# A change to a kernel

A Trainium2 kernel in Tile. Each change is traced through the code before it is run; then its result is given, and at the end why.

## The inputs

From the reference program:

~~~python
D_MODEL = 1024
BATCH = 1
SEQ = 1024
DEPTH = 2
GRID_W = 64
CTX_LEN = 256
EPS = 1e-6
MLA_HEADS = 8
MLA_NOPE = 64
MLA_ROPE = 32
MLA_V = 64
MLA_Q_RANK = 384
MLA_KV_RANK = 256
MLA_SCALE = (MLA_NOPE + MLA_ROPE) ** -0.5
ROPE_BASE = 10000.0
Q_BLOCK = 128
CM_CHUNK = 128
CM_GROUPS = 4
CM_GROUP_DIM = 128
CM_WIDTH = CM_GROUPS * CM_GROUP_DIM
GLA_HEADS = 4
GLA_DK = 128
GLA_DV = 256
GLA_GATE_RANK = 16
GLA_TAU = 16.0
GLA_CHUNK = 64
D_FF = 4 * D_MODEL
E_Q = MLA_Q_RANK
E_KV = E_Q + MLA_KV_RANK
E_R = E_KV + MLA_ROPE
E_U = E_R + CM_WIDTH
EVEN_IN = E_U + CM_WIDTH
EVEN_MIX = MLA_HEADS * MLA_V + CM_WIDTH
O_K = GLA_HEADS * GLA_DK
O_V = O_K + GLA_HEADS * GLA_DV
O_ZF = O_V + GLA_GATE_RANK
O_ZB = O_ZF + GLA_GATE_RANK
O_Q = O_ZB + GLA_HEADS * GLA_DK
ODD_MIX = GLA_HEADS * GLA_DV
ODD_IN = O_Q + ODD_MIX
N_EVEN = (DEPTH + 1) // 2
N_ODD = DEPTH // 2
kernel_name = "hybrid_mla_chunkmlp_gla_dit"
F32 = jnp.float32
_first_inputs = setup_inputs
~~~

The reference program's inputs, by name, type and shape:

~~~text
x: float32 [1, 1024, 1024]
c: float32 [1, 1024]
ctx: float32 [1, 256, 1024]
c_ctx: float32 [1024]
ada_w: float32 [2, 1024, 6144]
ada_b: float32 [2, 6144]
norm1_g: float32 [2, 1024]
norm2_g: float32 [2, 1024]
mlp_w1: float32 [2, 1024, 4096]
mlp_w2: float32 [2, 4096, 1024]
ev_w_in: float32 [1, 1024, 1696]
ev_q_norm: float32 [1, 384]
ev_w_uq: float32 [1, 384, 768]
ev_kv_norm: float32 [1, 256]
ev_w_ukv: float32 [1, 256, 1024]
ev_cm_norm: float32 [1, 128]
ev_cm_ws: float32 [1, 4, 128, 128]
ev_cm_bs: float32 [1, 4, 128]
ev_w_out: float32 [1, 1024, 1024]
od_w_in: float32 [1, 1024, 3104]
od_w_gf: float32 [1, 16, 512]
od_b_gf: float32 [1, 512]
od_w_gb: float32 [1, 16, 512]
od_b_gb: float32 [1, 512]
od_o_norm: float32 [1, 256]
od_w_out: float32 [1, 1024, 1024]
final_g: float32 [1024]
~~~

## The kernel

This version passes the check below. Parts that the changes do not touch are left out, as marked.

~~~python
from contextlib import ExitStack
import concourse.bass as bass
import concourse.tile as tile
from concourse import mybir
from concourse.masks import make_identity
from concourse._compat import with_exitstack
F32 = mybir.dt.float32
F32R = mybir.dt.float32r
U8 = mybir.dt.uint8
AF = mybir.ActivationFunctionType
ALU = mybir.AluOpType
AX = mybir.AxisListType
P = 128
D = 1024
ND = D // P
SEQ = 1024
CTX = 256
TOK = SEQ + CTX
EPS = 1e-6
TCS = ((0, 512), (512, 512), (1024, 256))
HEADS = 8
MLA_SCALE = 96.0 ** -0.5
NFF = 32
GH = 4
TAU_INV = 1.0 / 16.0
DK_SCALE = 128.0 ** -0.5
# ... lines 27 to 30 left out
V_BGF = V_CM + 1
V_BGB = V_BGF + 4
# ... lines 33 to 44 left out
STEPS = (("A11", "11", "b"), ("A12", "21", "a"), ("S2", "T2", "b"), ("S1", "T1", "c"), ("S3", "T3", "b"),
         ("S4", "22", "c"), ("A22", "T4", "b"))
STEPS2 = STEPS[:5] + (STEPS[6], STEPS[5])
LAST = {"a": "A12", "b": "A22", "c": "S4"}
HID = {"11": (0, 0), "T4": (0, 1), "22": (1, 0), "T2": (1, 1), "T1": (2, 0), "T3": (2, 1), "21": (3, 0), "12": (3, 1)}
READS = {"A11": (0, 0), "A12": (0, 0), "S2": (1, 0), "S1": (1, 1), "S3": (1, 1), "S4": (1, 0), "A22": (0, 1)}
FINAL = {(0, 0): "A12", (0, 1): "A22", (1, 0): "S4", (1, 1): "S3"}
LEAD = 4
class Later:
    def __init__(self):
        self.q = []
    def add(self, delay, fn):
        self.q.append([delay, fn])
    def tick(self):
        for e in self.q:
            e[0] -= 1
        ready = [e for e in self.q if e[0] <= 0]
# ... lines 62 to 90 left out
):
    nc = tc.nc
    uid = [0]
    def nm(s):
        uid[0] += 1
        return f"{s}{uid[0]}"
    cst = ctx.enter_context(tc.tile_pool(name="cst", bufs=1))
    sp = ctx.enter_context(tc.tile_pool(name="slots", bufs=NSLOT))
# ... lines 99 to 101 left out
    raws = ctx.enter_context(tc.tile_pool(name="raws", bufs=3))
# ... lines 103 to 106 left out
    def slot(shape, dt=F32, n="s"):
        return sp.tile([P] + shape, dt, name=nm(n), tag="s")
    def tmp(shape, dt=F32, n="t"):
        return tp.tile([P] + shape, dt, name=nm(n), tag="t")
    def small(w, n="m"):
        return sm.tile([P, w], F32, name=nm(n), tag="m%d" % w)
    def bank(shape, n="b"):
        return banks.tile([P] + shape, F32, name=nm(n), tag="b")
# ... lines 115 to 127 left out
    def split(dst, src, hi=None, lo=None):
        rounded(hi or nc.scalar, dst[0], src)
        (lo or nc.vector).tensor_sub(dst[1], src, f(dst[0]))
    def split_w(raw, n=1024, hi=None, lo=None):
# ... lines 132 to 134 left out
    def load_w(src, n=1024):
        raw = raws.tile([P, n], F32, name=nm("raw"), tag="raw")
        nc.sync.dma_start(raw, src)
        return split_w(raw, n, lo=W.lo)
    class Weights:
# ... lines 140 to 142 left out
        def add(self, *thunks):
            self.todo += thunks
# ... lines 145 to 147 left out
        def take(self, depth=None):
            self.fill(1 + (self.depth if depth is None else depth))
            return self.got.pop(0)
    def mm3(ps, a, b, start, stop, more=False):
        (ah, al), (bh, bl) = a, b
        nc.tensor.matmul(ps, lhsT=ah, rhs=bh, start=start, stop=False, skip_group_check=more)
        nc.tensor.matmul(ps, lhsT=ah, rhs=bl, start=False, stop=False, skip_group_check=more)
        nc.tensor.matmul(ps, lhsT=al, rhs=bh, start=False, stop=stop, skip_group_check=more)
    def gemm_k(outs, h, ks=range(ND), nk=ND):
        for k in ks:
            cs = slice(k * P, (k + 1) * P)
            for ps, (hi, lo) in outs:
                mm3(ps, (hi[:, cs], lo[:, cs]), h[k], k == 0, k == nk - 1)
    def gemm(ps, w, h, nk=ND):
        gemm_k([(ps, w)], h, range(nk), nk)
    def sumsq(acc, xa, n, add=None):
        if acc is None:
            acc = tmp([n], n="acc")
            nc.scalar.activation(acc, xa, AF.Square)
        else:
            sq = tmp([n], n="sq")
            nc.scalar.activation(sq, xa, AF.Square)
            (add or nc.vector).tensor_add(acc, acc, sq)
        return acc
    def rstd_begin(acc, n, dim):
        nb = n // P
        ps = bank([512])[:, :nb]
# ... lines 175 to 185 left out
        ps = bank([512])[:, :n]
        nc.tensor.matmul(ps, lhsT=ones[:, :P], rhs=acc, start=True, stop=True)
# ... lines 188 to 208 left out
    def norm_hi(x, y, ab, d, dst, n):
# ... lines 210 to 213 left out
        def lo():
# ... lines 215 to 219 left out
        tiles = ()
    def load_x(src, t0, n):
        out = Acts()
        out.tiles = []
# ... lines 224 to 263 left out
    def run(gen, n=None):
        for _ in gen:
            if n is not None:
                n -= 1
                if n <= 0:
                    return
# ... lines 270 to 287 left out
    def k_weights(j):
        raw = tmp([256], n="wkr")
# ... lines 290 to 292 left out
    def q_weights(h):
        raw = tmp([384], n="wqr")
# ... lines 295 to 297 left out
    def even_proj():
        later = Later()
        xs = [load_x(xT, *TCS[0]), None, None]
        accs = [None] * 3
# ... lines 302 to 309 left out
        tiles = {}
        raw_u = {}
        def fetch(k):
            tiles[k] = {p: ada_tile(0, p, k) for p in (1, 0)}
            if k % 2 == 0:
                raw_u[k] = slot([1024], n="raw")
                nc.sync.dma_start(raw_u[k], ev_wu[k // 2])
# ... lines 317 to 365 left out
        SP, PE, ACT = mybir.EngineType.SP, mybir.EngineType.PE, mybir.EngineType.Activation
        in_order = ExitStack()
        in_order.enter_context(tc.manual_schedule(engines={SP, PE, ACT}))
# ... lines 369 to 376 left out
        lo = u_norm(0, 0)
# ... lines 378 to 381 left out
        xs[1] = load_x(xT, *TCS[1])
# ... lines 383 to 428 left out
        xs[0] = xs[1] = None
        xs[2] = load_x(xT, *TCS[2])
# ... lines 431 to 436 left out
        def v_block(half, b, wv):
            i, o = divmod(b, 4)
            ps = bank([512])[:, :256]
            bs = slice(o * P, (o + 1) * P)
            for k in range(ND):
                hh, hl = hs[i][k]
                cs = slice((k % 4) * 256, (k % 4) * 256 + 256)
# ... lines 444 to 493 left out
        xs[2] = None
# ... lines 495 to 512 left out
        for w0, nw, g0 in ((7, 2, V_KVN), (4, 3, V_QN)):
            ws = lat_w
            parts = []
            for i, (t0, n) in enumerate(TCS):
# ... lines 517 to 531 left out
                def begin(acc=acc, n=n, nw=nw, begun=begun):
                    begun.append(rstd_begin(acc, n, nw * P))
# ... lines 534 to 556 left out
    def k_rope(ps, i, t0, n):
        t = tmp([n], n="kt")
        if i < 2:
            cs = slot([2, n], n="rope")
# ... lines 561 to 573 left out
    def attention(lat, later, bg, wv, tail):
# ... lines 575 to 577 left out
        for i, (t0, n) in enumerate(TCS):
            pair = []
            for e in range(2):
                t = slot([2, n], F32R, n="K") if n == 512 else kc[:, e]
                rows = slice(64, 128) if e == 0 else slice(0, 64)
# ... lines 583 to 600 left out
        def keys_put(j, e):
            rows = slice(64 * e, 64 * e + 64)
# ... lines 603 to 622 left out
        def values(b):
            i, o = divmod(b, 4)
            bs = slice(o * P, (o + 1) * P)
# ... lines 626 to 647 left out
        class Unit:
# ... lines 649 to 727 left out
            def weigh(self):
# ... lines 729 to 739 left out
                lo = tmp([256], n="avl")
# ... lines 741 to 750 left out
        def side(k):
            h, i, pr = units[k]
            for b in VSIDE[k] if k < len(VSIDE) else ():
                yield lambda b=b: values(b)
# ... lines 755 to 771 left out
        LAG = 2
        steps = {}
        none = iter(())
        for k in range(len(units) + LAG):
# ... lines 776 to 782 left out
            now, old, last = steps.get(k, {}), steps.get(k - 1, {}), steps.pop(k - LAG, {})
# ... lines 784 to 797 left out
    class Norm:
# ... lines 799 to 801 left out
        def begin(self, i):
            self.y[i] = rstd_begin(self.accs[i], self.tcs[i][1], D)
        def end(self, i):
            self.y[i] = rstd_end(self.y[i], True)
            self.d[i] = 0
# ... lines 807 to 814 left out
    def load_mixed(tcs, kts, order, hs, late=(), have=()):
        W.fill(1)
        for i in order:
            fresh = new_acts(ND - len(have), tcs[i][1])
            for k in kts:
                if k not in have:
                    hs[i][k] = fresh.pop(0)
            for k in kts:
                if k not in late and k not in have:
                    load_part(tcs, i, k, hs)
                    yield
    on_chip = set()
    def load_part(tcs, i, k, hs):
        t0, n = tcs[i]
        t = tmp([n], n="cat")
        nc.sync.dma_start(t, cat[k, :, t0:t0 + n])
        split(hs[i][k], t)
        on_chip.add((i, k))
    def out_proj(tcs, kts, gate, xsrc, order, ab, hs, load, bg, rest, held, pace=0, late=(), beside=None):
        xs = [None] * len(tcs)
        W.fill(2)
        if not pace:
            run(load, ND - 2 if beside else None)
        accs = [None] * len(tcs)
        norm = Norm(xs, accs, tcs, ab)
        def fetch():
            for i in order:
                xs[i] = load_x(xsrc, *tcs[i])
        def block(w, d, i):
            n = tcs[i][1]
            ps = bank([512])[:, :n]
            for k in kts:
                ks = slice(k * P, (k + 1) * P)
                if (d, i) == (0, order[0]):
                    if k == held:
                        run(rest)
                        if not beside:
                            run(load)
                        for j in order:
                            for l in late:
                                load_part(tcs, j, l, hs)
                        if pace:
                            fetch()
                    elif pace:
                        while (0, k) not in on_chip:
                            run(load, 1)
                        run(rest, pace)
                mm3(ps, (w[0][:, ks], w[1][:, ks]), hs[i][k], k == kts[0], k == kts[-1])
            x = xs[i][d]
            nc.vector.scalar_tensor_tensor(x, ps, gate[i][:, d:d + 1], x, op0=ALU.mult, op1=ALU.add)
            accs[i] = sumsq(accs[i], x, n)
        if beside:
            ws = []
            for d in range(ND):
                ws.append(W.take())
                if d == 0:
                    fetch()
                block(ws[d], d, order[0])
                if d == 2:
                    run(load)
            hs[order[0]] = None
            for d in range(ND):
                block(ws[d], d, order[1])
                ws[d] = None
                beside(norm, d)
            hs[order[1]] = None
            return norm
        for d in range(ND - 2):
            w = W.take()
            if d == 0 and not pace:
                fetch()
            for i in order:
                block(w, d, i)
                if i in OPI:
                    run(bg, 1)
            w = None
        run(bg)
        ws = [W.take(), W.take()]
        for o, i in enumerate(order):
            for e in range(2):
                block(ws[e], ND - 2 + e, i)
                if o > 0:
                    (norm.end if e else norm.begin)(order[o - 1])
                if o > 1:
                    norm.apply(order[0], 4 * (e + 1))
            hs[i] = None
        return norm
    def first_gemm(norm, order, ws, out, mid):
        last = order[-1]
        for o, i in enumerate(order):
            n = norm.tcs[i][1]
            pss = [bank([512])[:, :n] for _ in ws]
            for k in range(ND):
                norm.apply(i, k + 1)
                if o == 0 and k == 4:
                    norm.begin(last)
                if o == 0 and k == 7:
                    norm.end(last)
                gemm_k(list(zip(pss, ws)), norm.hs[i], [k])
            if o + 1 < len(order):
                norm.apply(order[o + 1], AHEAD[norm.tcs[order[o + 1]][1] < 512])
            if o == 0:
                W.lo = nc.gpsimd
                mid()
                W.lo = nc.vector
            for j, ps in enumerate(pss):
                out(j, i, ps)
        return norm.hs
    def mlp(l, norm, order, gate, bg, ab, parts=None, done=None):
        nch = NFF // 2
        tcs, xs = norm.tcs, norm.xs
        whole = [(i, 0, tcs[i][1]) for i in order]
        parts = parts or whole
        name = lambda p: p[0] if parts is whole else parts.index(p)
        accs = [None] * 3
        after = Norm(xs, accs, tcs, ab)
        if parts is not whole:
            after = Norm([[x[:, p[1]:p[2]] for x in xs[p[0]]] for p in parts], accs,
                         [(0, p[2] - p[1]) for p in parts], ab)
        hs = None
        for c in range(nch):
            hid = [[None] * 2 for _ in tcs]
            hc = {}
            def act(j, i, ps):
                n = tcs[i][1]
                r = tmp([n], n="relu")
# ... lines 941 to 948 left out
                split((t[:, 0], t[:, 1]), r)
                hid[i][j] = (t[:, 0], t[:, 1])
            if c == 0:
                ws = [W.take(0), W.take(0)]
                hs = first_gemm(norm, order, ws, act, lambda: W.fill(2))
                ws = None
            else:
                for j in range(2):
                    w = W.take()
                    for i in order:
                        ps = bank([512])[:, :tcs[i][1]]
# ... lines 960 to 964 left out
            wb = [W.take(1), W.take(1)]
            last = c == nch - 1
            for o, p in enumerate(parts if last else whole):
                i, lo, hi = p
                n = hi - lo
                key = name(p) if last else None
                before = name(parts[o - 1]) if last and o else None
                for d in range(ND):
                    ps = bank([512])[:, :n]
                    ds = slice(d * P, (d + 1) * P)
                    for j in range(2):
                        mm3(ps, (wb[j][0][:, ds], wb[j][1][:, ds]), [h[:, lo:hi] for h in hid[i][j]], j == 0, j == 1)
                    x = xs[i][d][:, lo:hi]
                    nc.vector.scalar_tensor_tensor(x, ps, gate[i][:, d:d + 1], x, op0=ALU.mult, op1=ALU.add)
                    if last:
                        accs[key] = sumsq(accs[key], x, n, nc.gpsimd if d < 4 else nc.vector)
                        if o > 0 and d == 4:
                            after.begin(before)
                        if o > 0 and d == 7:
                            after.end(before)
                        if o > 1:
                            if done:
                                done(after, 0, d)
                            else:
                                after.apply(order[0], d + 1)
                if o == 0:
                    W.fill(2)
                run(bg, 2)
        run(bg)
        return after
    class FastMlp:
        NP, GP = NFF // 2, 4
        def __init__(self, l, lead):
            self.l, self.lead = l, lead
            self.B = {c: [None] * 4 for c in COMBOS}
            self.ts, self.hids = {}, {}
            self.raw, self.sums, self.ops = {}, {}, {}
        def operand(self, c, j):
            t = slot([2, 512], F32R, n="B")
            self.B[c][j] = (t[:, 0], t[:, 1])
            return self.B[c][j]
        def scaled(self, i, k):
            j, e = k % 4, k // 4
            if (i, j) not in self.ts:
                self.ts[i, j] = slot([2, 512], n="t")
            a = self.norm.ab[0][0]
            nc.vector.scalar_tensor_tensor(self.ts[i, j][:, e], self.xs[i][k], a[:, k:k + 1], self.norm.y[i],
                                           op0=ALU.mult, op1=ALU.mult)
        def shifted(self, c, k):
            b = self.norm.ab[0][1][:, k:k + 1]
            t = self.ts[int(c[1]) - 1, k % 4][:, k // 4]
            hi, lo = self.operand(c, k % 4)
            nc.scalar.activation(hi, t, AF.Identity, bias=b)
            nc.vector.scalar_tensor_tensor(lo, t, b, f(hi), op0=ALU.add, op1=ALU.subtract)
        def half(self, k):
            self.scaled(0, k)
            self.shifted(("11", "21")[k // 4], k)
        def spill(self, i):
            t0, n = TCS[i]
            for j, t in enumerate(self.xs[i].tiles):
                nc.sync.dma_start(xsp[2 * j:2 * j + 2, :, t0:t0 + n].rearrange("d p t -> p d t"), t)
        def combine(self, c, j):
            b2 = self.norm.ab[0][1][:, j + 4:j + 5]
            (t11, t21), (t12, t22) = [[self.ts[i, j][:, e] for e in range(2)] for i in range(2)]
            v = nc.vector
            if c == "T1":
                self.T[j] = tmp([512], n="T")
                v.tensor_sub(self.T[j], t12, t11)
                split(self.operand(c, j), self.T[j])
            elif c == "T2":
                v.scalar_tensor_tensor(t11, t22, b2, self.T.pop(j), op0=ALU.add, op1=ALU.subtract)
                split(self.operand(c, j), t11)
            elif c == "T3":
                v.scalar_tensor_tensor(t12, t22, self.db[:, j:j + 1], t12, op0=ALU.add, op1=ALU.subtract)
                split(self.operand(c, j), t12)
            else:
                v.scalar_tensor_tensor(t21, t21, b2, t11, op0=ALU.add, op1=ALU.subtract)
                split(self.operand(c, j), t21)
                del self.ts[0, j], self.ts[1, j]
        def beside(self, norm, d):
            if d == 1:
                self.norm, self.xs = norm, norm.xs
                norm.begin(0)
                b = norm.ab[0][1]
                self.db = small(4, n="db")
                nc.vector.tensor_sub(self.db, b[:, 4:8], b[:, 0:4])
            elif d == 2:
                norm.end(0)
            elif 3 <= d < 7:
                for k in (2 * d - 6, 2 * d - 5):
# ... lines 1055 to 1060 stand in the diff
                mm3(ps, (w[0][:, cs], w[1][:, cs]), self.B[c][j], start and j == 0, j == 3, not start)
        class Hidden:
            def __init__(self, p):
                self.p = p
                self.q = {}
            def at(self, c):
                k, e = HID[c]
                if k not in self.q:
                    self.q[k] = slot([2, 512], n="hid")
                return self.q[k][:, e]
            def square(self, c, a, b=None):
                if b is None:
                    t = tmp([512], n="c")
                    nc.scalar.copy(t, a)
                else:
                    t = tmp([512], n="c")
# ... lines 1077 to 1083 stand in the diff
            led = p < self.lead
            if p not in self.hids:
                self.hids[p] = self.Hidden(p)
            h = self.hids[p]
            if c == "A11":
                h.s1 = h.at("T4") if led else tmp([512], n="s1")
                nc.scalar.copy(h.s1, ps)
            elif c == "A12":
                h.square("11", ps, h.s1)
            elif c == "S1":
                h.u4 = h.at("T2") if led else tmp([512], n="p5")
                nc.scalar.copy(h.u4, ps)
            elif c == "S2":
# ... lines 1097 to 1103 stand in the diff
            elif c == "S3":
                h.square("22", ps, h.u4)
            elif c == "S4":
                h.square("12", ps, h.u4 if led else h.u2)
                h.sub("T1", "12", "11")
                h.sub("T2", "22", "T1")
                h.store(1)
                h.sub("T3", "22", "12")
                h.store(2)
            else:
                h.square("21", ps, h.u2 if led else None)
                h.store(3, 1)
                h.sub("T4", "21", "T2")
                h.store(0)
                del self.hids[p]
        def quarter(self, p, c):
            return self.raw[p, int(c[1]) - 1][:, (int(c[2]) - 1) * 512:int(c[2]) * 512]
        def load_pair(self, p):
            for e in range(2):
# ... lines 1123 to 1192 stand in the diff
            steps = [(p, c) for p in range(NP) for c, _, _ in STEPS
                     if p >= self.lead or c in ("S3", "S4", "A22")]
# ... lines 1195 to 1210 stand in the diff
                new = o not in held
# ... lines 1212 to 1231 stand in the diff
                g.tensor_add(r("A21"), r("A21"), r("A22"))
                g.tensor_sub(r("A11"), r("A21"), r("A11"))
                g.tensor_sub(r("A12"), r("A12"), r("A11"))
            src = {"S1": "A21", "S2": "A11", "S4": "A12"}.get(c, c)
# ... lines 1236 to 1278 stand in the diff
                cuts = [(0, 256), (256, 512)] if last else [(0, 512)]
                for g in range(4):
                    if new:
                        held[o, g] = bank([512])
                for lo, hi in cuts:
# ... lines 1284 to 1301 stand in the diff
                            if (lo, g) == (0, 2):
                                after.end(0)
                            if lo == 0 and g == 3:
                                for d in range(4):
                                    done(after, 0, d)
                            if (lo, g) == (256, 1):
                                after.begin(1)
                            if (lo, g) == (256, 2):
                                for d in range(4, ND):
# ... lines 1311 to 1317 stand in the diff
            return after
    def gla_prep(ks, qs):
        H = {}
        def prep(hd):
            h = H[hd] = {"V": []}
            for b0, nb in ((0, 4), (4, 4), (8, 2)):
                t = slot([4, 256], n="gv")
                nc.sync.dma_start(t[:, :nb], vsp[hd, b0:b0 + nb].rearrange("b p c -> p b c"))
                h["V"] += [t[:, j] for j in range(nb)]
            for d in range(2):
                cum, cumc = slot([1024], n="cum"), tmp([256], n="cumc")
                nc.sync.dma_start(cum, gsp[hd, d, :, 0:SEQ])
                nc.sync.dma_start(cumc, gsp[hd, d, :, SEQ:TOK])
                c3 = cum.rearrange("p (b t) -> p b t", t=P)
                last, mid = (127, 63) if d == 0 else (0, 64)
                dec = small(8, n="dec")
                nc.scalar.activation(dec, c3[:, :, last], AF.Exp, scale=TAU_INV)
                e0 = slot([8, P], n="e0")
                nc.gpsimd.tensor_sub(e0, c3, c3[:, :, mid:mid + 1].to_broadcast([P, 8, P]))
                e1 = slot([8, P], n="e1")
                nc.gpsimd.tensor_sub(e1, c3[:, :, last:last + 1].to_broadcast([P, 8, P]), c3)
                yield
                qt_, kt_ = slot([1024], n="qt"), e0.rearrange("p b t -> p (b t)")
                nc.scalar.activation(qt_, kt_, AF.Exp, scale=TAU_INV)
                nc.scalar.activation(kt_, kt_, AF.Exp, scale=-TAU_INV)
                q_s, k_e = cum, e1.rearrange("p b t -> p (b t)")
                nc.scalar.activation(k_e, k_e, AF.Exp, scale=TAU_INV)
                nc.scalar.activation(q_s, cum, AF.Exp, scale=TAU_INV)
                lc = CTX - 1 if d == 0 else 0
                k_c = tmp([256], n="kec")
                nc.vector.tensor_sub(k_c, cumc[:, lc:lc + 1].to_broadcast([P, CTX]), cumc)
                nc.scalar.activation(k_c, k_c, AF.Exp, scale=TAU_INV)
                nc.vector.tensor_mul(k_c, k_c, ks[hd, 2])
                yield
                for i in range(2):
                    sl = slice(i * 512, (i + 1) * 512)
                    nc.vector.tensor_mul(qt_[:, sl], qt_[:, sl], qs[hd, i])
                    nc.vector.tensor_mul(kt_[:, sl], kt_[:, sl], ks[hd, i])
                    nc.gpsimd.tensor_mul(k_e[:, sl], k_e[:, sl], ks[hd, i])
                    (nc.gpsimd if i else nc.vector).tensor_mul(q_s[:, sl], q_s[:, sl], qs[hd, i])
                    if i == 0:
                        yield
# ... lines 1360 to 1363 left out
                nc.gpsimd.tensor_scalar(qz[:, :, keep], q3[:, :, keep], 1.0, 1.0, op0=ALU.mult, op1=ALU.mult)
                yield
                h[d] = dict(q=(q3, qz) if d == 0 else (qz, q3), k=kt_, q_s=q_s, k_e=k_e, k_c=k_c, dec=dec)
                yield
        return prep, H
    def gla(prep, H, mixed, tail):
# ... lines 1370 to 1377 left out
        def heavy(hd):
            h = H.pop(hd)
            V = h["V"]
            for d in range(2):
                g = h[d]
                g["kb"] = kb = slot([8, P], n="ket")
                for e in range(2):
                    tb = bank([4, P])
# ... lines 1386 to 1389 left out
                tb = bank([4, P])
                for j in range(2):
                    nc.tensor.transpose(tb[:, j], g["k_c"][:, j * P:(j + 1) * P], ident)
                g["kc"] = tmp([2, P], n="kcb")
                nc.scalar.copy(g["kc"], tb[:, 0:2])
                del g["k_e"], g["k_c"]
                later.tick()
                yield
            at = slot([8, P], n="a")
            pas = {}
            def a_mm(b):
                bs = slice(b * P, (b + 1) * P)
                if b % 2 == 0:
                    pas[b // 2] = bank([2, 2, P])
# ... lines 1404 to 1409 left out
            def a_out(b):
                pa, a2 = pas.pop(b // 2), at[:, b:b + 2]
                nc.vector.tensor_mul(a2, pa[:, :, 0], dbl)
                nc.vector.copy_predicated(a2, low.bitcast(U8), pa[:, :, 1])
            for b in range(8):
                a_mm(b)
                if b % 2:
                    a_out(b - 1)
                    later.tick()
                    yield
            orders = (list(range(8)), list(range(7, -1, -1)))
            S = [[slot([4, 256], n="S") for _ in range(2)] for _ in range(2)]
            at_ = lambda d, b: S[d][b // 4][:, b % 4]
            for n in range(8):
                for d in range(2):
                    g = h[d]
                    order = orders[d]
                    ps = bank([512])[:, :256]
                    if n == 0:
                        for j in range(2):
                            nc.tensor.matmul(ps, lhsT=g["kc"][:, j], rhs=V[8 + j], start=j == 0, stop=j == 1)
                        nc.scalar.copy(at_(d, order[0]), ps)
                    else:
                        b = order[n - 1]
                        nc.tensor.matmul(ps, lhsT=g["kb"][:, b], rhs=V[b], start=True, stop=True)
                        nc.vector.scalar_tensor_tensor(at_(d, order[n]), at_(d, b), g["dec"][:, b:b + 1], ps,
                                                       op0=ALU.mult, op1=ALU.add)
                if n % 2:
                    later.tick()
                    yield
            o_sb = [slot([4, 256], n="o") for _ in range(2)]
            ss = small(8, n="oss")
            for n in range(8):
                b = (3, 4, 2, 5, 1, 6, 0, 7)[n]
                bs = slice(b * P, (b + 1) * P)
                po = bank([512])[:, :256]
                nc.tensor.matmul(po, lhsT=at[:, b], rhs=V[b], start=True, stop=False)
                for d in range(2):
                    nc.tensor.matmul(po, lhsT=h[d]["q_s"][:, bs], rhs=at_(d, b), start=False, stop=d == 1)
                o = o_sb[b // 4][:, b % 4]
                nc.scalar.copy(o, po)
                sq = tmp([256], n="osq")
                nc.scalar.activation(sq, o, AF.Square, accum_out=ss[:, b:b + 1])
                if n % 2:
                    later.tick()
                    yield
# ... lines 1456 to 1461 left out
            def load_r():
                for c in range(2):
                    rs.append(slot([2, 512], n="rr"))
                    nc.sync.dma_start(rs[c], rsp[hd * 2 + c].rearrange("p (i t) -> p i t", i=2))
            def store(c):
                r = rs[c]
                for i in range(2):
                    tb = bank([4, P])
                    for j in range(4):
                        nc.tensor.transpose(tb[:, j], o_sb[i][:, j, c * P:(c + 1) * P], ident)
                    nc.vector.scalar_tensor_tensor(r[:, i], tb.rearrange("p j t -> p (j t)"),
                                                   vec[:, V_ON + c:V_ON + c + 1], r[:, i], op0=ALU.mult, op1=ALU.mult)
                    if hd == GH - 1:
                        mixed[i][hd * 2 + c], = new_acts(1, 512)
                        split(mixed[i][hd * 2 + c], r[:, i])
# ... lines 1477 to 1480 left out
            else:
                later.add(3, load_r)
            later.add(1, lambda: scale(0))
            later.add(2, lambda: scale(1))
            later.add(4, lambda: store(0))
            later.add(5, lambda: store(1))
        for hd in range(GH):
            a = heavy(hd)
            last = hd == GH - 1
            b = tail if last else prep(hd + 1)
            for n, _ in enumerate(a):
                for _ in range((TAIL if last else PREP).count("%x" % n)):
                    run(b, 1)
            if not last:
                run(b)
        def rest():
            later.flush()
            yield
        return rest()
    def odd_proj(norm, order):
        zs = [None] * 3
        ks, qs = {}, {}
        held = {}
        xs = norm.xs
        def put(dst, hd, i, ps, act, scale=1.0):
            n = TCS[i][1]
            per = 1024 // n
            key = id(dst), i, hd // per
            if key not in held:
                held[key] = slot([per, n], n="kq")
            dst[hd, i] = held[key][:, hd % per]
# ... lines 1512 to 1522 left out
        ws = [W.take(0), W.take(0)]
        hs = first_gemm(norm, order, ws, out, lambda: W.fill(1))
        ws = None
        for i in range(2):
            t0, n = TCS[i]
            for j, t in enumerate(xs[i].tiles):
                nc.sync.dma_start(xsp[2 * j:2 * j + 2, :, t0:t0 + n].rearrange("d p t -> p d t"), t)
        xs[:] = []
# ... lines 1531 to 1538 left out
        def gates():
            for hd in range(GH):
                for d in range(2):
                    b0 = (V_BGF, V_BGB)[d] + hd
                    bcol = vec[:, b0:b0 + 1]
                    for i, (t0, n) in enumerate(TCS):
                        ps = bank([512])[:, :n]
                        nc.tensor.matmul(ps, lhsT=wg[0:96, d, hd * P:(hd + 1) * P], rhs=zs[i][0:96],
                                         start=True, stop=True)
                        yield
                        l = tmp([n], n="lg")
# ... lines 1550 to 1552 left out
                        g = tmp([n], n="ls")
                        nc.vector.tensor_scalar(g, ps, bcol, 0.0, op0=ALU.add, op1=ALU.min)
# ... lines 1555 to 1563 left out
        jobs = [(ks, hd, TCS, 1.0) for hd in range(1, 4)] + [(qs, hd, TCS[:2], DK_SCALE) for hd in range(4)]
# ... lines 1565 to 1571 left out
        for qt in range(4):
            wv = [W.take(1), W.take(1)]
            for b in range(10):
                i, o = divmod(b, 4)
                ps = bank([512])[:, :256]
                for k in range(ND):
                    hh, hl = hs[i][k]
                    bs = slice(o * P, (o + 1) * P)
                    cs = slice((k % 4) * 256, (k % 4) * 256 + 256)
# ... lines 1581 to 1596 left out
        first = prep(0)
# ... lines 1598 to 1612 left out
    W = Weights()
# ... lines 1614 to 1633 left out
    norm = out_proj(TCS, kts, both(0, 2), xT, O3, mods2(0, 3), mixed, load, mods34(), att, 3, 2, (3,))
    bg = chain(*(ada(1, p, (0, 1) if p < 2 else (0,)) for p in range(6)))
    norm = mlp(0, norm, O3, both(0, 5), bg, mods2(1, 0))
# ... lines 1637 to 1641 left out
    norm = out_proj(TCS[:2], kts, both(1, 2), xsp, O2, mods2(1, 3), mixed, load, iter(()), rest, ND - 2, beside=fast.beside)
# ... lines 1643 to 1652 left out
    norm = fast.run(both(1, 5), [(0, 0, 512), (1, 0, 256), (1, 256, 512)], finish)
# ... lines 1654 to 1659 left out
def _rope_tables(np):
# ... lines 1661 to 1666 left out
    cs = np.ones((32, TOK), np.float32)
# ... lines 1668 to 1721 left out
def kernel(**inputs):
# ... lines 1723 to 1730 left out
    for name in _ORDER:
        a = _np.ascontiguousarray(laid[name])
        arrays[f"in_{name}"] = a
        args.append(nc.dram_tensor(f"in_{name}", a.shape, _mybir.dt.from_np(a.dtype), kind="ExternalInput").ap())
    args.append(nc.dram_tensor("outT", (D, SEQ), F32, kind="ExternalOutput").ap())
# ... lines 1736 to 1739 left out
~~~

## The check

Each version is built for the chip and then run in the instruction-level simulator with its race detector on. The run must end, and the outputs must be finite and agree with the reference within bounds. A version can fail by a data race, a semaphore race, a deadlock, NaN or inf, wrong values, a read of memory that it has not written, or a refusal by the build. The simulator fills memory that was never written with NaN and refuses most reads of bytes that still belong to an earlier tile. Tile gives a tile its slot at its first write; tiles of one tag take their slots in the order in which the code first writes them, while other ready work may be reordered; a deadlock over slots is found when the kernel is built.

## Change 1, to the kernel above

~~~diff
--- before.py
+++ after.py
@@ -1055,6 +1055,11 @@
                     self.half(k)
                 if d == 6:
                     self.spill(0)
+            if d >= 6:
+                for p in range(self.lead // 2 * (d - 6), self.lead // 2 * (d - 5)):
+                    self.load_pair(p)
+                    self.add_up(p, "S1")
+                    self.prepare(p, "S1")
         def product(self, ps, w, c, start):
             for j in range(4):
                 cs = slice(j * P, (j + 1) * P)
@@ -1077,7 +1082,7 @@
                     nc.vector.tensor_add(t, a, b)
                 nc.vector.scalar_tensor_tensor(self.at(c), t, 0.0, t, op0=ALU.max, op1=ALU.mult)
             def sub(self, c, a, b):
-                nc.gpsimd.tensor_sub(self.at(c), self.at(a), self.at(b))
+                nc.vector.tensor_sub(self.at(c), self.at(a), self.at(b))
             def store(self, k, n=2):
                 nc.gpsimd.dma_start(hsp[self.p, 2 * k:2 * k + n].rearrange("c p t -> p c t"), self.q[k][:, :n])
         def took(self, p, c, ps):
@@ -1097,7 +1102,7 @@
                 if led:
                     h.u2 = h.s1
                     nc.vector.tensor_add(h.u2, ps, h.s1)
-                    nc.gpsimd.tensor_add(h.u4, h.u4, h.u2)
+                    nc.vector.tensor_add(h.u4, h.u4, h.u2)
                 else:
                     h.u2 = tmp([512], n="u2")
                     nc.scalar.copy(h.u2, ps)
@@ -1123,70 +1128,84 @@
                 self.raw[p, e] = (raws.tile([P, 1024], F32, name=nm("raw"), tag="raw") if e == 0
                                   else slot([1024], n="raw"))
                 nc.sync.dma_start(self.raw[p, e], w1[self.l, 2 * p + e])
-        def add_up(self, p, which=("S1", "S2", "S3", "S4")):
-            S = {c: tmp([512], n="S") for c in which}
-            g, q = nc.gpsimd, lambda c: self.quarter(p, c)
-            g.tensor_add(S["S1"], q("A21"), q("A22"))
-            g.tensor_sub(S["S2"], S["S1"], q("A11"))
-            if "S3" in S:
-                g.tensor_sub(S["S3"], q("A11"), q("A21"))
-                g.tensor_sub(S["S4"], q("A12"), S["S2"])
-            for c in S:
-                self.sums[p, c] = S[c]
+        def add_up(self, p, c):
+            v, q, S = nc.vector, lambda c: self.quarter(p, c), self.sums
+            S[p, c] = tmp([512], n="S")
+            if c == "S1":
+                v.tensor_add(S[p, c], q("A21"), q("A22"))
+            elif c == "S2":
+                v.tensor_sub(S[p, c], S[p, "S1"], q("A11"))
+            elif c == "S3":
+                v.tensor_sub(S[p, c], q("A11"), q("A21"))
+            else:
+                v.tensor_sub(S[p, c], q("A12"), S[p, "S2"])
         def prepare(self, p, c):
             t = slot([2, 512], F32R, n="W")
             self.ops[p, c] = (t[:, 0], t[:, 1])
-            split(self.ops[p, c], self.sums.pop((p, c)) if c[0] == "S" else self.quarter(p, c))
+            split(self.ops[p, c], self.sums[p, c] if c[0] == "S" else self.quarter(p, c))
             if c == "A22":
                 del self.raw[p, 0], self.raw[p, 1]
+                for s in ("S1", "S2", "S3", "S4"):
+                    del self.sums[p, s]
         def begin(self):
             norm, lead = self.norm, self.lead
-            norm.begin(1)
-            norm.end(1)
             self.T = {}
-            second = []
-            for j in range(4):
-                second.append(lambda j=j: (self.scaled(1, j), self.scaled(1, j + 4), self.combine("T1", j)))
-            for j in range(4):
-                second.append(lambda j=j: self.combine("T2", j))
-            for j in range(4):
-                second.append(lambda j=j: self.combine("T3", j))
-            for j in range(4):
-                second.append(lambda j=j: self.shifted("22", j + 4))
-            for j in range(4):
-                second.append(lambda j=j: self.combine("T4", j))
-            def more(n):
-                for _ in range(n):
-                    if second:
-                        second.pop(0)()
-            for p in range(lead):
-                w = W.take(lead - 1 - p)
+            def early(p):
+                w = W.take(min(lead - 1 - p, 1))
                 for e, c in ((0, "A11"), (1, "A12")):
                     ps = bank([512])
                     self.product(ps, (w[0][:, e * 512:e * 512 + 512], w[1][:, e * 512:e * 512 + 512]),
                                  ("11", "21")[e], True)
-                    self.took(p, c, ps)
-                w = None
-                more(1)
-            more(4 - lead)
+                    yield lambda p=p, c=c, ps=ps: self.took(p, c, ps)
+            def middle(c, b, p):
+                ps = bank([512])
+                self.product(ps, self.ops.pop((p, c)), b, True)
+                return lambda: self.took(p, c, ps)
+            a0, a1 = early(0)
+            norm.begin(1)
+            a0()
+            b0, = [next(e1 := early(1))]
+            norm.end(1)
+            a1()
+            b1 = next(e1)
+            for j in range(4):
+                self.scaled(1, j)
+            b0()
+            for j in (0, 1):
+                self.combine("T1", j)
+            b1()
+            for j in (2, 3):
+                self.combine("T1", j)
+            for p in range(2, lead):
+                late = list(early(p))
+                for j in ((4, 5), (6, 7))[p - 2]:
+                    self.scaled(1, j)
+                for t in late:
+                    t()
             self.spill(1)
             for p in range(lead):
-                self.load_pair(p)
-                self.add_up(p, ("S1", "S2"))
-                self.prepare(p, "S1")
-                if p < lead - 1:
-                    del self.raw[p, 0], self.raw[p, 1]
-            for c, b in (("S1", "T1"), ("S2", "T2")):
-                for p in range(lead):
-                    ps = bank([512])
-                    if c == "S1":
-                        self.prepare(p, "S2")
-                    self.product(ps, self.ops.pop((p, c)), b, True)
-                    self.took(p, c, ps)
-                    more((4 + lead - 1) // lead)
-            more(99)
-            self.raw.clear()
-            self.sums.clear()
+                t = middle("S1", "T1", p)
+                self.combine("T2", p)
+                self.add_up(p, "S2")
+                self.prepare(p, "S2")
+                t()
+            for p in range(lead):
+                del self.raw[p, 0], self.raw[p, 1], self.sums[p, "S1"], self.sums[p, "S2"]
+                if p == 0:
+                    self.load_pair(0)
+                t = middle("S2", "T2", p)
+                self.combine("T3", p)
+                if p == 1:
+                    for s in ("S1", "S2", "S3", "S4"):
+                        self.add_up(0, s)
+                t()
+            self.prepare(0, "S3")
+            self.prepare(0, "S4")
+            for j in range(4):
+                self.shifted("22", j + 4)
+            self.prepare(0, "A22")
+            for j in range(4):
+                self.combine("T4", j)
             self.norm.xs = self.xs = None
         def first(self, nearly):
             NP = self.NP
@@ -1195,16 +1214,18 @@
             todo, n = [], 0
             for p in range(NP):
                 mine = [c for q, c in steps if q == p]
-                todo.append((n - 8, len(todo), lambda p=p: self.load_pair(p)))
-                todo.append((n - 5, len(todo), lambda p=p: self.add_up(p)))
-                for k, c in enumerate(mine):
-                    todo.append((n - 3 + k, len(todo), lambda p=p, c=c: self.prepare(p, c)))
+                if p > 0:
+                    todo.append((n - 8, lambda p=p: self.load_pair(p)))
+                    for k, c in enumerate(("S1", "S2", "S3", "S4")):
+                        todo.append((n - 5 + k / 4, lambda p=p, c=c: self.add_up(p, c)))
+                    for k, c in enumerate(mine):
+                        todo.append((n - 3.5 + k, lambda p=p, c=c: self.prepare(p, c)))
                 n += len(mine)
-            todo.sort(key=lambda t: t[:2])
-            held = {}
+            todo.sort(key=lambda t: t[0])
+            held, last = {}, None
             for n, (p, c) in enumerate(steps):
                 while todo and todo[0][0] <= n:
-                    todo.pop(0)[2]()
+                    todo.pop(0)[1]()
                 if len(steps) - n in nearly:
                     nearly[len(steps) - n]()
                 _, b, o = STEPS[[s[0] for s in STEPS].index(c)]
@@ -1212,20 +1233,22 @@
                 if new:
                     held[o] = bank([512])
                 self.product(held[o], self.ops.pop((p, c)), b, new)
-                self.took(p, c, held[o])
+                if last:
+                    last()
+                last = lambda p=p, c=c, ps=held[o]: self.took(p, c, ps)
                 if n + 7 >= len(steps):
                     self.B[b] = None
                 if LAST[o] == c:
                     del held[o]
-        def load_rows(self, c):
+            last()
+        def load_rows(self, c, e):
             for p in range(c * self.GP, (c + 1) * self.GP):
-                for e in range(2):
-                    self.raw[p, e] = slot([1024], n="raw")
-                    nc.sync.dma_start(self.raw[p, e], w2[self.l, 2 * p + e])
+                self.raw[p, e] = slot([1024], n="raw")
+                nc.sync.dma_start(self.raw[p, e], w2[self.l, 2 * p + e])
         def rows(self, p, c):
             return self.raw[p, int(c[2]) - 1][:, (int(c[1]) - 1) * 512:int(c[1]) * 512]
         def weight(self, p, c):
-            g, r = nc.gpsimd, lambda c: self.rows(p, c)
+            g, r = nc.vector, lambda c: self.rows(p, c)
             if c == "S2":
                 self.sums[p] = tmp([512], n="S3") if p % 4 < 2 else slot([512], n="S3")
                 g.tensor_sub(self.sums[p], r("A11"), r("A21"))
@@ -1236,43 +1259,65 @@
             t = slot([2, 512], F32R, n="W")
             split((t[:, 0], t[:, 1]), self.sums.pop(p) if c == "S3" else r(src))
             return t[:, 0], t[:, 1]
-        def combos(self, c, b):
+        def fetch(self, c, s):
+            k, e = HID[STEPS2[s][1]]
             out = []
             for q in range(2):
                 p0 = c * self.GP + 2 * q
                 r = slot([2, 512], n="hr")
-                k, e = HID[b]
                 nc.sync.dma_start(r, hsp[p0:p0 + 2, 2 * k + e].rearrange("q p t -> p q t"))
-                for e in range(2):
-                    t = slot([2, 512], F32R, n="B")
-                    split((t[:, 0], t[:, 1]), r[:, e], lo=nc.gpsimd if (q, e) == (1, 1) else nc.vector)
-                    out.append((t[:, 0], t[:, 1]))
+                out += [r[:, 0], r[:, 1]]
             return out
-        def made(self, c, s):
-            w, b, _ = STEPS2[s]
-            out = [self.weight(c * self.GP + j, w) for j in range(self.GP)], self.combos(c, b)
-            if s == 6:
-                for j in range(self.GP):
-                    del self.raw[c * self.GP + j, 0], self.raw[c * self.GP + j, 1]
+        def made(self, c, s, hr, j):
+            w = self.weight(c * self.GP + j, STEPS2[s][0])
+            t = slot([2, 512], F32R, n="B")
+            split((t[:, 0], t[:, 1]), hr[j])
+            hr[j] = None
+            return w, (t[:, 0], t[:, 1])
+        def run(self, gate, parts, done):
+            order = ExitStack()
+            EN = mybir.EngineType
+            order.enter_context(tc.manual_schedule(engines={EN.SP, EN.PE, EN.Activation, EN.DVE, EN.Pool}))
+            out = self.all(gate, parts, done)
+            order.close()
             return out
-        def run(self, gate, parts, done):
+        def all(self, gate, parts, done):
             NP, GP = self.NP, self.GP
-            ready = []
+            jobs = [(c, s) for c in range(NP // GP) for s in range(7)]
+            hrs, ready = {}, {}
             self.begin()
-            self.first({3: lambda: self.load_rows(0), 1: lambda: ready.append(self.made(0, 0))})
-            jobs = [(c, s) for c in range(NP // GP) for s in range(7)]
-            ready.append(self.made(*jobs[1]))
+            def fetch(n):
+                hrs[n] = self.fetch(*jobs[n])
+            def make(n, j):
+                ready.setdefault(n, []).append(self.made(*jobs[n], hrs[n], j))
+            self.first({6: lambda: self.load_rows(0, 0), 4: lambda: (fetch(0), make(0, 0), make(0, 1)),
+                        3: lambda: (self.load_rows(0, 1), make(0, 2), make(0, 3)), 2: lambda: fetch(1),
+                        1: lambda: (make(1, 0), make(1, 1))})
+            make(1, 2)
+            make(1, 3)
             xs = [load_x(xsp, *TCS[i]) for i in range(2)]
             accs = [None] * len(parts)
             after = Norm([[x[:, q[1]:q[2]] for x in xs[q[0]]] for q in parts], accs,
                          [(0, q[2] - q[1]) for q in parts], self.norm.ab)
             held = {}
+            def add(n, g, lo, hi, ps):
+                c, s = jobs[n]
+                name = STEPS2[s][0]
+                i, m = READS[name]
+                d = 4 * m + g
+                x = xs[i][d][:, lo:hi]
+                nc.vector.scalar_tensor_tensor(x, ps, gate[i][:, d:d + 1], x, op0=ALU.mult, op1=ALU.add)
+                if c == NP // GP - 1:
+                    for key, (pi, p0, p1) in enumerate(parts):
+                        if pi == i and FINAL[i, m] == name and lo <= p0 < hi:
+                            accs[key] = sumsq(accs[key], xs[i][d][:, p0:p1], p1 - p0)
+            left = []
             for n, (c, s) in enumerate(jobs):
-                if s == 3 and (c + 1) * GP < NP:
-                    self.load_rows(c + 1)
-                if 0 < n < len(jobs) - 1:
-                    ready.append(self.made(*jobs[n + 1]))
-                ws, bs = ready.pop(0)
+                if s in (3, 4) and (c + 1) * GP < NP:
+                    self.load_rows(c + 1, s - 3)
+                if n + 2 < len(jobs):
+                    fetch(n + 2)
+                ops = ready.pop(n)
                 name, _, o = STEPS2[s]
                 new = (o, 0) not in held
                 last = n == len(jobs) - 1
@@ -1284,18 +1329,17 @@
                     for g in range(4):
                         ps = held[o, g][:, lo:hi]
                         for j in range(GP):
+                            (wh, wl), b = ops[j]
                             cs = slice(g * P, (g + 1) * P)
-                            mm3(ps, (ws[j][0][:, cs], ws[j][1][:, cs]), [h[:, lo:hi] for h in bs[j]],
-                                new and j == 0, j == GP - 1, not new)
-                        i, m = READS[name]
-                        d = 4 * m + g
-                        x = xs[i][d][:, lo:hi]
-                        nc.vector.scalar_tensor_tensor(x, ps, gate[i][:, d:d + 1], x, op0=ALU.mult, op1=ALU.add)
-                        if c == NP // GP - 1:
-                            for key, (pi, p0, p1) in enumerate(parts):
-                                if pi == i and FINAL[i, m] == name and lo <= p0 < hi:
-                                    accs[key] = sumsq(accs[key], xs[i][d][:, p0:p1], p1 - p0,
-                                                      nc.gpsimd if g < 2 else nc.vector)
+                            mm3(ps, (wh[:, cs], wl[:, cs]), [h[:, lo:hi] for h in b], new and j == 0, j == GP - 1, not new)
+                        if left:
+                            left.pop(0)()
+                        if last:
+                            add(n, g, lo, hi, ps)
+                        else:
+                            left.append(lambda n=n, g=g, ps=ps: add(n, g, 0, 512, ps))
+                        if n > 0 and n + 1 < len(jobs):
+                            make(n + 1, g)
                         if last:
                             if (lo, g) == (0, 0):
                                 after.begin(0)
@@ -1311,7 +1355,9 @@
                                     done(after, 0, d)
                             if (lo, g) == (256, 3):
                                 after.end(1)
-                ws = bs = None
+                if s == 6:
+                    for j in range(GP):
+                        del self.raw[c * GP + j, 0], self.raw[c * GP + j, 1]
                 if LAST[o] == name:
                     for g in range(4):
                         del held[o, g]
~~~

### Trace

1. The hunks, in order.
 - `beside`: for `d >= 6` it adds `load_pair`, `add_up(p, "S1")` and `prepare(p, "S1")`. These touch tag "raw" in `raws`, and tags "s" and "t".
 - `Hidden.sub` and `took` S2: the Pool subtract and add move to VectorE.
 - `add_up`: one combination per call, on VectorE, kept in `self.sums`. `prepare` no longer pops, and deletes all four sums at "A22".
 - `begin`: rewritten with `early` and `middle`. The second-half work is interleaved, pair 0 is loaded a second time, and S3, S4 and A22 of pair 0 are prepared.
 - `first`: pair 0 leaves the todo list, and `took` is delayed by one step.
 - `load_rows(c, e)`, `fetch`, `made(.., j)`: finer pieces of the second GEMM.
 - `run`: wraps `all` in `manual_schedule` over SP, PE, Activation, DVE and Pool.
 - `all`: each `add` before the last job is delayed by one step, operands are made one per g, and raw deletion moves from `made` to the end of the s == 6 trip.

2. The value of `lead`. The new `begin` runs `for p in range(lead): ... self.combine("T2", p)`, while `product` reads `self.B[c][j]` for j 0..3. Four T2 operands are therefore needed. `((4, 5), (6, 7))[p - 2]` serves p = 2 and 3 only. With `LEAD = 4`, lead is 4. `lead // 2 * (d - 6)` gives pairs 0,1 at d=6 and 2,3 at d=7, so all four are covered.

3. Arithmetic of the combinations. S1 = A21+A22, S2 = S1-A11, S3 = A11-A21, S4 = A12-S2, as before. In `begin`, T1 of j uses t12 (`scaled(1, j)`, j 0..3) and t11, both written earlier. T2 needs t22, which is written by `scaled(1, 4..7)` in the p=2 and p=3 trips, before the first T2. T3 overwrites t12 after T1 has read it. T4 reads t11 holding T2, and `shifted("22")` reads t22, which nothing overwrites. Values hold.

4. Names. `prepare(p, "A22")` deletes S1..S4 of p. For p=0 these are remade at `if p == 1`, after the deletion in trip 0, and raw[0,*] is loaded again in trip 0. For p = 1..3, `begin` deletes sums and raws, and `first` makes them again. `a0, a1 = early(0)` runs the generator to its end and gets two thunks. `next(e1 := early(1))` followed by `next(e1)` gives two more. No missing key appears.

5. New engine choices. `sub`, `add_up` and `weight` now run on VectorE with SBUF operands, which is legal. `nc.vector.tensor_add(h.u4, h.u4, h.u2)` is also SBUF only. `tensor_add(h.u2, ps, h.s1)` has one PSUM input, within the Trainium skill's PSUM page limit of one.

6. Slots of tag "raw". `raws` has `bufs=3`. `load_pair` takes `raws.tile([P, 1024], F32, ..., tag="raw") if e == 0`, and `load_w` takes the same tag for every weight. Are more than three held at once? Before the change each pair ran load, S1 and S2 in one trip, so raw[p,0] had its last reader in that trip. Now `beside` reads only "A21" and "A22" (raw[p,1]) for S1. raw[p,0] is first read by `add_up(p, "S2")` through `q("A11")`, and that call stands in the S1/T1 loop of `begin`.
 - d=6: raw[0,0] and raw[1,0] take two slots.
 - d=7: raw[2,0] takes the third. raw[3,0] is a fourth and must wait for the release of raw[0,0], which is after `add_up(0, "S2")`.

7. Is waiting alone fatal? If nothing before `add_up(0, "S2")` needs a later "raw" tile, the wait ends. `early(p)` calls `W.take(min(lead - 1 - p, 1))`: p=0 fills to 2, p=1 to 2, p=2 to 2, p=3 to 1. The weights of the four leading pairs thus reach w0,w1 at p=0, w2 at p=1 and w3 at p=2, unless fetched earlier. Each fetch goes through `load_w`, which writes a fresh "raw" tile. Tiles of one tag are first written in code order, so w2's and w3's raw tiles stand behind raw[3,0].

8. The circle. raw[3,0] waits for raw[0,0]. raw[0,0] is released by VectorE's `tensor_sub` in `add_up(0, "S2")`. The new `manual_schedule` keeps DVE and PE in code order, so that subtract stands after `t()` of early(2) and early(3). These read PSUM written by `product` with w2 and w3. Those weights need raw tiles behind raw[3,0]. No instruction in the circle can go first. The deletion `del self.raw[p, 0]` stands even later, in the S2 loop.

9. Could w2 and w3 already be on chip? The last `W.take()` in `out_proj` is at d=7 of the first loop, before any `beside` call. It leaves `W.depth` weights ahead, and the value of `depth` and the filling of `W.todo` are left out. Only a depth of four would cover w3, each weight holding a split pair of 1024 columns. The new `min(..., 1)` asks for one ahead, and the old code asked for lead-1-p explicitly. Depth four would make either argument pointless. If any of w0..w3 remains to be fetched, the circle of step 8 closes.

10. Could free reordering escape it? Instructions of `beside` lie outside the manual region, but the subtract that frees the slot is inside it, and the first-write order of one tag is fixed. The tag does not let w2 overtake raw[3,0], so reordering on the other side does not help.

11. The second GEMM, briefly. `left` holds one add. Each g issues the next product before adding the previous one, so there is a lag of one. When n is last, `left.pop(0)()` clears the previous job's add before the first direct `add`. `make(n + 1, g)` runs for n > 0, while jobs 0 and 1 are made around `first`. `fetch(n + 2)` precedes `make(n + 2, ..)`. hsp reads in `fetch` name rows stored by the Pool DMA, and Tile tracks that dependency. Held banks are deleted after `left` has captured `ps`, and the read stays ahead of the next writer in the code. This part closes.

12. Weighing. Operand legality, names and values hold. The four tiles of step 6 against three slots, joined to the in-order engines and the later weight loads, give a cyclic wait over slots that the build would find. Unseen are the prefetch depth and the filling of `W.todo`. A deadlock is the forecast.

Verdict before the run: it deadlocks (chance of passing: 13 in 100).

### Result

The version deadlocked.

~~~text
DeadlockException: Deadlock detected!
Tile raw3669_20077 (needed by I-20078, InstDMACopy from kernel.py::1130) is waiting for a slot of tag 'raw' of pool 'raws' (bufs=3); all of that tag's slots are held by raw3655_20021, raw3659_20030, raw3665_20068.
If the tiles on a line above must be live at the same time, raise bufs= for their tag or give some of them another tag.
  line 1782, in kernel: with _tile.TileContext(nc) as tc:
~~~

## Trying a fix

Steps 6 and 8 found it: `raw3655`, `raw3659` and `raw3665` are halves 0 of pairs 0 to 2, and `raw3669` is pair 3's. S1 reads only half 1; half 0 can wait until S2, which also keeps the later weights' raw tiles ahead of it.

~~~diff
--- before.py
+++ after.py
@@ -1058,7 +1058,8 @@
             if d >= 6:
                 for p in range(self.lead // 2 * (d - 6), self.lead // 2 * (d - 5)):
-                    self.load_pair(p)
+                    self.load_pair(p, (1,))
                     self.add_up(p, "S1")
                     self.prepare(p, "S1")
+                    del self.raw[p, 1]
         def product(self, ps, w, c, start):
             for j in range(4):
@@ -1124,6 +1125,6 @@
         def quarter(self, p, c):
             return self.raw[p, int(c[1]) - 1][:, (int(c[2]) - 1) * 512:int(c[2]) * 512]
-        def load_pair(self, p):
-            for e in range(2):
+        def load_pair(self, p, halves=(0, 1)):
+            for e in halves:
                 self.raw[p, e] = (raws.tile([P, 1024], F32, name=nm("raw"), tag="raw") if e == 0
                                   else slot([1024], n="raw"))
@@ -1185,11 +1186,12 @@
             self.spill(1)
             for p in range(lead):
+                self.load_pair(p, (0,))
                 t = middle("S1", "T1", p)
                 self.combine("T2", p)
                 self.add_up(p, "S2")
                 self.prepare(p, "S2")
+                del self.raw[p, 0], self.sums[p, "S1"], self.sums[p, "S2"]
                 t()
             for p in range(lead):
-                del self.raw[p, 0], self.raw[p, 1], self.sums[p, "S1"], self.sums[p, "S2"]
                 if p == 0:
                     self.load_pair(0)
~~~

`beside` now takes no tile of `raws`, and each S1/T1 trip takes one half 0 and drops it after S2, so three slots suffice; `first` never holds more than three pairs. S1 sits in `A21` and `A22`, S2 adds only `A11`, so values hold. Tiles of tags "s" and "t" live no longer than before. A second deadlock over those tags or the banks, hidden until now by the first, remains the main risk. Chance of passing: 60 in 100.

The patched version passed the check.

The run confirms that the build now orders every instruction and that the outputs agree; it does not show that `w2` or `w3` closed the circle, since step 8 rests on left-out lines. The patch cures the fault for the check and was not run on a chip. It gives up loading half 0 within `beside`. The loads could also stand together after `self.spill(1)`, still ahead of the S2 readers.

## Why change 1 failed

A slot is freed only after its tile's last reader, and one tag's tiles are first written in code order; the second rule stands in the check's description, and the message names the three tiles that still hold the slots. Before the change, the loop in `begin` loaded a pair, made S1 and S2 and reached the last reader of `raw[p, 0]` in one trip, after every early product. So the fourth tile waited for nothing behind itself.

On a chip. The build stops while the instructions are being ordered, so no program exists and nothing reaches a chip.

The trace in hindsight. The verdict was right, and step 6 found the wait with its count of four tiles against three slots, which alone is not yet a deadlock. Steps 8, 9 and 12 rest on left-out lines, the value of `W.depth` and the filling of `W.todo`. A possible shorter route was not considered: in code order the DMA of `raw[3, 1]` stands behind that of `raw[3, 0]` on `nc.sync`, and `add_up(3, "S1")`, which needs it, stands before pair 0's subtract. `beside` lies outside the `manual_schedule` of `run`, so the printed code does not show that this order is kept. The patched version removes both routes, so its pass does not separate them. It keeps the material that step 11 cleared.

To carry over. When a load is moved earlier than its readers, count the tiles of its tag that are live until each one's last reader against `bufs`. Then check whether the reader that frees a slot stands, by engine order or by its data, behind work that needs the waiting tile, a later tile of that tag, or anything queued behind either.
